# A change to a kernel

A Trainium2 kernel in raw Bass. Each change is traced through the code before it is run; then its result is given, and at the end why.

## The inputs

From the reference program:

~~~python
D_MODEL = 1024
BATCH = 1
SEQ = 1024
DEPTH = 1
PLE_DIM = 256
GRID_W = 64
H_DIFF = 4
DH_DIFF = 64
DV_DIFF = 2 * DH_DIFF
H_NA = 8
DH_NA = 64
WIN_R = 8
WIN_C = 16
N_BUCKETS = 32
MAX_DIST = 128
Q_BLOCK = 128
W_A = H_DIFF * DV_DIFF
W_B = H_NA * DH_NA
D_MIX = W_A + W_B
SPLITS = (
    2 * H_DIFF * DH_DIFF,
    2 * H_DIFF * DH_DIFF,
    W_A,
    W_A,
    W_B,
    W_B,
    W_B,
    W_B,
)
D_IN = sum(SPLITS)
EPS = 1e-6
NEG = -1e30
_first_inputs = first_inputs
_narrow_inputs = first_inputs
DEPTH_2 = 2
SSM_GROUP = 16
N_GROUPS = D_MODEL // SSM_GROUP
SSM_STATE = 64
DT_MIN = 1e-3
DT_MAX = 1e-1
N_HEADS = 8
QK_NOPE = 128
QK_ROPE = 64
V_HEAD = 128
Q_LORA = 384
KV_LORA = 256
ROPE_THETA = 10000.0
SM_SCALE = (QK_NOPE + QK_ROPE) ** -0.5
NEG_INF = -1e30
D_FF = 4 * D_MODEL
N_A_LAYERS = DEPTH_2 // 2
N_B_LAYERS = DEPTH_2 - N_A_LAYERS
DN_ALPHA = (2 * DEPTH_2) ** 0.25
DN_BETA = (8 * DEPTH_2) ** -0.25
LN_EPS = 1e-5
RMS_EPS = 1e-6
_drawn_inputs = setup_inputs
def setup_inputs(seed=0):
    out = dict(first_inputs(seed))
    for name, value in second_inputs(seed + 1).items():
        if name != "x":
            out[name + "_2"] = value
    return out
def setup_inputs(seed=0):
    import zlib
    import numpy as np
    out = dict(_drawn_inputs(seed))
    spreads = {}
    factors = {'ssm_lam_re_2': 8.0,
     'ssm_lam_im_2': 2.829,
     'ssm_log_dt_2': 2.872,
     'ssm_b_re_2': 3.937,
     'ssm_b_im_2': 3.941,
     'ssm_c_re_2': 4.003,
     'ssm_c_im_2': 3.935,
     'kv_norm_g_2': 8.0,
     'q_norm_g_2': 8.0}
    for name, (base, spread) in spreads.items():
        noise = np.random.default_rng([zlib.crc32(name.encode()), seed]).standard_normal(out[name].shape)
        drawn = base * np.exp(spread * noise) if base else spread * noise
        out[name] = __import__('jax').numpy.asarray(drawn.astype(out[name].dtype))
    for name, factor in factors.items():
        out[name] = (out[name] * factor).astype(out[name].dtype)
    return out
~~~

## The kernel

This version passes the check below. Parts that the changes do not touch are left out, as marked.

~~~python
from contextlib import ExitStack
import numpy as np
import concourse.bass as bass
from concourse import mybir
F32 = mybir.dt.float32
F32R = mybir.dt.float32r
I32 = mybir.dt.int32
ALU = mybir.AluOpType
ACT = mybir.ActivationFunctionType
AX_X = mybir.AxisListType.X
P = 128
SEQ = 1024
D = 1024
NT = SEQ // P
KT = D // P
HALF = 512
CH = 256
# ... lines 18 to 20 left out
NEG = -1e30
H_DIFF, DH = 4, 64
H_NA = 8
GRID_W, WIN_R, WIN_C = 64, 8, 16
LAM_INIT = 0.8 - 0.6
PLE = 256
N_GROUPS, GCH, NST = 64, 16, 64
PAIRS = N_GROUPS // 2
CL = 8
NCHK = SEQ // CL
N_HEADS, NOPE, ROPE, VH = 8, 128, 64, 128
Q_LORA, KV_LORA = 384, 256
SM_SCALE = float((NOPE + ROPE) ** -0.5)
D_FF = 4096
FB = 256
INV_2PI = 0.15915494309189535
STRIP_W = SEQ + 7 * P
ROUND_MAGIC = 12582912.0
PI_A, PI_B, PI_C = 6.28125, 0.0019350051879882812, 3.019916050561733e-07
DOWN = 2.0 ** -40
SUM_LIMIT = float(np.finfo(np.float32).max) * DOWN * DOWN
PI_SAFE = 3.1415925
KB = 1024
BASE = 16640
class Pair:
    def __init__(self, hi, lo):
        self.hi, self.lo = hi, lo
    def at(self, *idx):
        return Pair(self.hi[idx], self.lo[idx])
def f32(ap):
    return ap.bitcast(F32)
def mm3(nc, out, a, b, start, stop):
# ... lines 53 to 58 stand in the diff
        self.ps = ctx.enter_context(nc.psum_tensor("banks", [P, 8, HALF], F32))
        self.held = nc.alloc_semaphore(name="held")
        self.ident = self.at("ident", 206, [P, P])
        self.lamneg = self.at("lamneg", 207, [P, 1])
        self.neghalf = self.at("neghalf", 207.0625, [P, 1])
        self.eps = self.at("eps", 207.125, [P, 1])
    def at(self, name, kb, shape, dt=F32):
        self.count += 1
        return self.nc.alloc_sbuf_tensor_at(f"{name}_{self.count}", shape, dt, offset=int(BASE + kb * KB))
    def pair(self, name, kb, shape):
        size = 4 * int(np.prod(shape[1:])) / KB
        return Pair(self.at(name + "_hi", kb, shape, F32R), self.at(name + "_lo", kb + size, shape, F32R))
USED = []
def sems(nc, ctx, prefix, names):
    made = [nc.alloc_semaphore(name=f"{prefix}_{n}") for n in names.split()]
    USED.extend(made)
    return made
def recycle(nc, keep=()):
    nc.all_engine_barrier()
    nc.clear_and_free_semaphores([s for s in USED if s not in keep])
    USED[:] = keep
    nc.all_engine_barrier()
def row_bcast(ap, n=P):
    return ap.partition_broadcast(n)
class RowNorm:
    def __init__(self, nc, chip, tag, gain, shift, x, dst=None, banks=(4, 5, 6, 7)):
        self.nc, self.chip, self.x, self.dst, self.banks = nc, chip, x, dst, banks
        self.params = gain, shift
        self.gtile = chip.at("gain", 196, [P, D])
        self.btile = chip.at("shift", 200, [P, D])
        self.st = chip.at("stats", 206.5, [P, 2, 2, 6])
        self.mv = chip.at("meanvar", 206.625, [P, NT, 2])
# ... lines 91 to 135 left out
    def bank(self, j, q):
# ... lines 137 to 139 left out
    def turn(self, pe, j):
# ... lines 141 to 143 left out
        for q in range(2):
            for k in range(4):
                last = self.nc.tensor.transpose(self.bank(j, q)[:, k * P:(k + 1) * P],
                                                self.x[:, j, (4 * q + k) * P:(4 * q + k + 1) * P], self.chip.ident[:, :])
            last.then_inc(self.turned, 1)
    def high_parts(self, act, j):
        for q in range(2):
            act.wait_ge(self.turned, 2 * j + q + 1)
            self.nc.scalar.activation(self.view(self.dst.hi, j, q), self.bank(j, q).rearrange("p (k c) -> p k c", k=4),
# ... lines 153 to 156 left out
    def low_parts(self, dve, j):
        for q in range(2):
            dve.wait_ge(self.hi, 2 * j + q + 1)
            self.nc.vector.tensor_tensor(self.view(self.dst.lo, j, q), self.bank(j, q).rearrange("p (k c) -> p k c", k=4),
# ... lines 161 to 163 left out
class Stream:
    def __init__(self, nc, chip, ctx, tag, kb, kt, cols, sources, per=1):
# ... lines 166 to 180 left out
    def load_all(self, eng, chunks):
        if not self.begun:
            self.load(eng, 0, first=True)
        with eng.Fori(1, chunks) as n:
# ... lines 185 to 205 left out
    def split_all(self, pool, chunks, done, units):
        self.do_split(pool, 1, 1)
        if chunks > 2:
            with pool.Fori(0, chunks // 2 - 1) as i:
# ... lines 210 to 239 left out
        self.nc, self.chip, self.io = nc, chip, io
# ... lines 241 to 284 left out
UNITS = [(kind, n) for n in range(4) for kind in "DN"]
# ... lines 286 to 291 left out
def stage_mixers(nc, chip, io, ws, x1, x_rows):
    m = Mixers(nc, chip, io)
    NU, STEPS = len(UNITS), NT * len(UNITS)
# ... lines 295 to 302 left out
    def heads_made(u, q):
        return sum(UNITS[e][0] == "N" for e in range(u)) * 2 + q + 1
    def gate_bank(u):
        return 6 if u == NU - 1 else 4
# ... lines 307 to 311 left out
    with ExitStack() as ctx:
# ... lines 313 to 315 left out
        (s_load, s_const, s_ident, s_pad, s_rpb, s_wide, s_bst, s_gl, s_gs, s_xg, s_v, s_e, s_cm, s_bv, s_sed, s_lam) = sems(
            nc, ctx, "mxc", "load const ident pad rpb wide bst gl gs xg v e cm bv sed lam")
        (s_xs, s_xe, s_xp, s_xn, s_xt, s_xh, s_xl) = sems(nc, ctx, "mxn", "xs xe xp xn xt xh xl")
        (s_whi, s_split, s_p, s_pe, s_sq, s_red, s_rp, s_qn, s_qt, s_qh, s_ql) = sems(
            nc, ctx, "mxp", "whi split p pe sq red rp qn qt qh ql")
        (s_strip, s_edge, s_mask, s_maskd, s_colm, s_sc, s_add, s_nm, s_exp, s_dn, s_r, s_a, s_t, s_ta, s_td, s_o,
         s_ss, s_var, s_root, s_out) = sems(
            nc, ctx, "mxa", "strip edge mask maskd colm sc add nm exp dn r a t ta td o ss var root out")
        (s_sig, s_gm, s_gate, s_yt, s_yg, s_yh, s_yl, s_yd, s_back, s_x1, s_nr) = sems(
# ... lines 325 to 340 left out
        def _(sp):
            def weights(piece):
# ... lines 343 to 345 left out
                for h, col in enumerate(columns(c)):
                    sp.dma_start(m.raw[:, k:k + 2, h * P:h * P + P],
                                 w_in[:, k:k + 2, col:col + P]).then_inc(s_win[piece % 4], 16)
# ... lines 349 to 395 left out
            for u in range(NU - 1):
# ... lines 397 to 402 left out
                if u < NU - 2:
                    for t in range(4):
                        weights(4 * (2 * u + 4) + t)
                    sp.wait_ge(s_add, 2 * (NT * u + NT))
                    (strips if UNITS[u][0] == "D" else edges)(UNITS[u][1] + 1)
            sp.wait_ge(s_p, 2 * NT * NU)
            sp.wait_ge(s_split, 8 * NU)
            ws.load(sp, 0, first=True)
            for u in range(NU - 2):
                back(u)
            store(NU - 2)
            back(NU - 2)
            sp.dma_start(x1[:, :, :], x_rows).then_inc(s_x1, 16)
            sp.wait_ge(s_back, 32 * (NU - 1))
            sp.wait_ge(s_x1, 16)
        @block.gpsimd
        def _(pool):
# ... lines 420 to 457 left out
            def grid_bias(n, e):
                if e == 0:
                    pool.wait_ge(s_edge, 32 * (n + 1))
                    if n:
                        pool.wait_ge(s_add, 2 * (NT * (2 * n - 1) + NT))
# ... lines 463 to 472 left out
            nc.gpsimd.memset(chip.ident[:, :], 0.0).then_inc(s_const, 1)
            pool.wait_ge(s_const, 1)
            nc.gpsimd.affine_select(out=chip.ident[:, :], in_=chip.ident[:, :], compare_op=ALU.not_equal, fill=1.0,
# ... lines 476 to 507 left out
            for u in range(NU):
                for t in range(NT):
# ... lines 510 to 512 left out
                    if u < NU - 1 and t < 4:
# ... lines 514 to 516 left out
                    if u < NU - 1:
                        if 4 * (2 * u + 3) + t < 8 * NU:
# ... lines 519 to 523 left out
                    if u == NU - 1 and t == 2:
                        pool.wait_ge(s_out, NT * (NU - 1))
                        ws.do_split(pool, 0, 0)
        @block.tensor
        def _(pe):
            def norm_transposes(j):
# ... lines 530 to 532 left out
                for k in range(KT):
                    last = nc.tensor.transpose(chip.ps[:, 2 * (j % 2) + k // 4, (k % 4) * P:(k % 4 + 1) * P],
                                               m.x[:, j, k * P:k * P + P], chip.ident[:, :])
# ... lines 536 to 540 left out
            def project(n):
# ... lines 542 to 546 left out
                pe.wait_ge(s_pe, n)
# ... lines 548 to 552 left out
            def head_transposes(u, groups):
                pe.wait_ge(s_qn, NT * (u + 1))
                for a in groups:
                    for j in range(4):
                        last = nc.tensor.transpose(chip.ps[:, 4 + a % 2, j * P:(j + 1) * P],
                                                   m.qkn[:, 4 * (a % 2) + j, (a // 2) * P:(a // 2 + 1) * P], chip.ident[:, :])
                    last.then_inc(s_qt, 1)
            passes = ((m.qk.hi, m.qk.hi), (m.qk.hi, m.qk.lo), (m.qk.lo, m.qk.hi))
            def scores(g):
# ... lines 562 to 564 left out
                pe.wait_ge(s_add, 2 * g)
# ... lines 566 to 579 left out
            def out_taken(u, q):
                if UNITS[u][0] == "D":
                    pe.wait_ge(s_yl, 2 * u + q + 1)
                else:
                    pe.wait_ge(s_yg, heads_made(u, q))
            def transposes(g):
# ... lines 586 to 590 left out
                if t == 5 and u < NU - 1:
                    out_taken(u, 0)
                if t >= 6 and u < NU - 1:
# ... lines 594 to 598 left out
                else:
                    pe.wait_ge(s_nr, 2 * grids_before(g) + 2)
                    blocks = [(4 + n // 4, n % 4, p[:, n // 4, (n % 4) * P:(n % 4 + 1) * P]) for n in range(8)]
                    if grid_keys(t)[1] == 5:
                        pe.wait_ge(s_out, g)
                        for e in range(2):
                            nc.tensor.transpose(chip.ps[:, 7, e * P:(e + 1) * P], p[:, e, HALF:HALF + P], chip.ident[:, :])
                for bank, n, src in blocks:
                    last = nc.tensor.transpose(chip.ps[:, bank, n * P:(n + 1) * P], src, chip.ident[:, :])
                    if n == 3:
                        last.then_inc(s_t, 1)
            def values(g):
                u, t = g // NT, g % NT
                pe.wait_ge(s_ta, g + 1)
                pe.wait_ge(s_td, g + 1)
                pe.wait_ge(s_out, g)
                if t == 0:
                    pe.wait_ge(s_pe, 2 * NT * (u + 1))
                if kind_of(g) == "D":
                    for n in range(8):
                        last = nc.tensor.matmul(chip.ps[:, 7, 0:P], m.at[:, g % 2, n * P:(n + 1) * P],
                                                m.vz[:, u % 2, n, 0:P], start=n == 0, stop=n == 7)
                else:
                    first, n, _ = grid_keys(t)
                    for b in range(n):
                        for e in range(2):
                            rows = slice(e * DH, (e + 1) * DH)
                            last = nc.tensor.matmul(chip.ps[rows, 7, 0:P], m.vz[:, u % 2, first + b, rows],
                                                    m.at[:, e, b * P:(b + 1) * P], start=b == 0, stop=b == n - 1)
                last.then_inc(s_o, 1)
            def out_transposes(u, q):
                if UNITS[u][0] == "D":
                    pe.wait_ge(s_out, NT * u + 4 * q + 4)
                else:
                    pe.wait_ge(s_gate, 2 * u + q + 1)
                    if u < NU - 1:
                        pe.wait_ge(s_ta, NT * u + 5 + 5 * q)
                    if u == NU - 1 and q:
                        pe.wait_ge(s_yg, heads_made(u, 0))
                for n in range(4):
# ... lines 639 to 645 stand in the diff
                distance_bias(n)
            pe.wait_ge(s_bv, 4)
            project(0)
            norm_transposes(1)
            norm_transposes(2)
            project(1)
            norm_transposes(3)
            for j in range(2, NT):
                project(j)
                if j + 2 < NT:
                    norm_transposes(j + 2)
                if j == 7:
                    pe.wait_ge(s_const, 2)
                    pe.wait_ge(s_v, 4)
                    nc.tensor.matmul(chip.ps[:, 7, 0:1], m.onerow[:, :], m.lrow[:, :], start=True, stop=True).then_inc(s_cm, 1)
            for n in range(NT, 2 * NT):
                project(n)
                if n == NT + 2:
                    head_transposes(0, (0, 1))
                if n == NT + 4:
                    pe.wait_ge(s_ql, 2)
                    head_transposes(0, (2, 3))
                if n >= NT + 6:
                    scores(n - NT - 6)
            for u in range(NU):
                for t in range(NT):
                    g, n = NT * u + t, 2 * NT * (u + 1) + 2 * t
                    more = u < NU - 1
                    if more:
# ... lines 675 to 685 stand in the diff
                        out_transposes(u, 0)
                    values(g)
                    if t == 1 and u and UNITS[u - 1][0] == "D":
                        out_transposes(u - 1, 1)
                    if t == 4 and UNITS[u][0] == "D":
                        out_transposes(u, 0)
                    if more and t == 5:
                        head_transposes(u + 1, (0, 1))
                    if more and t == 6:
                        pe.wait_ge(s_ql, 4 * (u + 1) + 2)
                        head_transposes(u + 1, (2, 3))
                    if more and t == 7:
# ... lines 698 to 703 stand in the diff
                act.wait_ge(s_xin[j], 16)
                if j:
                    act.wait_ge(s_xs, j)
                nc.scalar.activation(m.xjunk[:, :], m.x[:, j, :], ACT.Square, scale=D ** -0.5,
                                     accum_out=m.ssx[:, j:j + 1]).then_inc(s_xs, 1)
            def norm_hi(j):
                for h in range(2):
                    act.wait_ge(s_xt, 2 * j + h + 1)
                    nc.scalar.activation(m.xt.hi[:, 4 * h:4 * h + 4, j * P:(j + 1) * P],
                                         chip.ps[:, 2 * (j % 2) + h, :].rearrange("p (k c) -> p k c", k=4),
                                         ACT.Copy).then_inc(s_xh, 1)
            def taken(n):
                u, b, j = n // (2 * NT), (n // NT) % 2, n % NT
                act.wait_ge(s_p, n + 1)
                src = chip.ps[:, 6, 0:CH]
                if b:
                    if u == 0 and j == 0:
                        act.wait_ge(s_bst, 16)
                    if u >= 2 and j == 0:
                        if UNITS[u][0] == "D":
                            act.wait_ge(s_out, NT * (u - 1))
                        else:
                            act.wait_ge(s_yt, 2 * (u - 1))
                    nc.scalar.activation(m.vz[:, u % 2, j, :], src, ACT.Copy).then_inc(s_pe, 1)
                    return
                a = NT * u + j
                if a >= 2:
                    act.wait_ge(s_red, a - 1)
                nc.scalar.activation(m.sq[:, a % 2, :, 0:DH], src.rearrange("p (h d) -> p h d", d=DH), ACT.Square,
                                     scale=DH ** -0.5).then_inc(s_sq, 1)
                if j == 0 and u:
                    act.wait_ge(s_qt, 4 * u)
                nc.scalar.activation(m.qkn[:, j, :], src, ACT.Copy).then_inc(s_pe, 1)
# ... lines 737 to 765 left out
            def out_hi(u, q):
                if UNITS[u][0] == "D":
                    act.wait_ge(s_yt, 2 * u + q + 1)
                else:
                    act.wait_ge(s_yg, heads_made(u, q))
                if u < NU - 1:
# ... lines 772 to 812 left out
            for u in range(NU):
                for t in range(NT):
                    g, n = NT * u + t, 2 * NT * (u + 1) + 2 * t
                    more = u < NU - 1
# ... lines 817 to 842 left out
                    elif more:
# ... lines 844 to 851 left out
            out_hi(NU - 1, 1)
        @block.vector
        def _(dve):
# ... lines 855 to 872 left out
            def head_scale(a):
                dve.wait_ge(s_rp, a + 1)
                dve.wait_ge(s_pe, 2 * NT * (a // NT) + a % NT + 1)
# ... lines 876 to 883 left out
            def biased(g):
# ... lines 885 to 893 left out
                for c in range(2):
                    if dense:
                        bias = m.strip[:, (7 - t) * P:(7 - t) * P + SEQ]
                    elif row is None:
# ... lines 898 to 901 left out
                    nc.vector.tensor_tensor_reduce(
                        m.s[:, g % 2, c, 0:w], chip.ps[:, 2 * c:2 * c + 2, :].rearrange("p a n -> p (a n)")[:, 0:w],
                        bias, 1.0, NEG if dense else 2 * NEG, ALU.add, ALU.max, m.mx[:, g % 2, c:c + 1]).then_inc(s_add, 1)
                    dve.wait_ge(s_add, 2 * g + c + 1)
# ... lines 906 to 956 left out
            def gated(u, q):
                if UNITS[u][0] == "N":
# ... lines 959 to 961 left out
                    nc.vector.tensor_tensor(rows, rows, chip.ps[:, gate_bank(u), :], ALU.mult).then_inc(s_yg, 1)
            def out_lo(u, q):
                dve.wait_ge(s_yh, 2 * u + q + 1)
                pair = (m.yst.hi[:, :], m.yst.lo[:, :]) if u < NU - 1 else (
# ... lines 966 to 1009 left out
            for u in range(NU):
                dense = UNITS[u][0] == "D"
                for t in range(NT):
                    g, a = NT * u + t, NT * (u + 1) + 2 * t
                    more = u < NU - 1
# ... lines 1015 to 1027 left out
                    elif kind_of(g + 1) == "N":
# ... lines 1029 to 1056 left out
            gated(NU - 1, 1)
            out_lo(NU - 1, 1)
# ... lines 1059 to 1064 left out
    both, bufs = [], []
# ... lines 1066 to 1072 left out
    ws.both = Pair(*both)
# ... lines 1074 to 1080 left out
class Product:
# ... lines 1082 to 1084 left out
        self.nc, self.chip, self.ws, self.rows, self.x, self.x_scale, self.norm = nc, chip, ws, rows, x, x_scale, norm
# ... lines 1086 to 1110 left out
    def pe(self, pe):
        ps, norm = self.chip.ps, self.norm
        for n in range(2):
            pe.wait_ge(self.ws.split, n + 1)
            for j in range(NT):
                if n:
                    pe.wait_ge(self.added, j + 1)
                elif j % 4 == 0:
# ... lines 1119 to 1145 left out
    def dve(self, dve, between=None):
        def add(u, cols, bank):
            dve.wait_ge(self.mm, u + 1)
            xx = self.x[:, u % NT, cols]
            self.nc.vector.scalar_tensor_tensor(xx, xx, self.x_scale, bank, ALU.mult, ALU.add).then_inc(self.added, 1)
# ... lines 1151 to 1200 left out
def stage_mixer_product(nc, chip, io, ws, yt, x, xt, pt, t, then):
    chunks = D // CH
# ... lines 1203 to 1205 left out
    with ExitStack() as ctx:
        s_mm, s_ev, s_tr, s_v, s_e, s_ap, s_bb, s_cc, s_p, s_pn, s_ph, s_pl, s_t, s_hi, s_lo = sems(
# ... lines 1208 to 1217 left out
        def bank(j, h):
# ... lines 1219 to 1244 left out
        def _(pe):
            def output_rows(c, n, bank):
                for b in range(4):
                    last = nc.tensor.transpose(chip.ps[:, bank, b * P:(b + 1) * P], t.cdup[c][:, 4 * n + b, :],
                                               chip.ident[:, :])
                last.then_inc(s_tr, 1)
            def embeddings(i):
                for j in range(2):
                    for k in range(KP):
                        last = nc.tensor.transpose(p_bank(i)[:, j, k, :], pn[:, (2 * i + j) % 4, k * P:(k + 1) * P],
                                                   chip.ident[:, :])
# ... lines 1256 to 1261 left out
            def turn(j):
                if j >= 2:
                    pe.wait_ge(s_lo, 2 * j - 2)
                pe.wait_ge(s_ev, narrow + j + 1)
                for h in range(2):
                    for k in range(4):
                        last = nc.tensor.transpose(bank(j, h)[:, k * P:(k + 1) * P],
                                                   x[:, j, (4 * h + k) * P:(4 * h + k + 1) * P], chip.ident[:, :])
                    last.then_inc(s_t, 1)
            for u in range(narrow):
# ... lines 1272 to 1274 left out
                if u >= 4:
                    pe.wait_ge(s_ev, u - 3)
                tile(chip.ps[:, u % 4, 0:CH], n, n, j).then_inc(s_mm, 1)
                if u == 5:
                    pe.wait_ge(t.landed, 160)
                    for c in range(2):
                        nc.tensor.transpose(chip.ps[:, 4, c * PAIRS:(c + 1) * PAIRS], t.lam_n[c][:, :],
                                            chip.ident[0:PAIRS, 0:PAIRS]).then_inc(s_tr, 1)
# ... lines 1283 to 1300 left out
            pe.wait_ge(ws.split, chunks)
            for j in range(NT):
                pe.wait_ge(s_ev, narrow + j - 3)
# ... lines 1304 to 1315 left out
        def _(act):
# ... lines 1317 to 1341 left out
            for j in range(NT):
                for h in range(2):
                    act.wait_ge(s_t, 2 * j + h + 1)
                    nc.scalar.activation(columns(xt.hi, j, h), bank(j, h).rearrange("p (k c) -> p k c", k=4),
                                         ACT.Copy).then_inc(s_hi, 1)
        @block.vector
        def _(dve):
            tiles, lows, embedded, ticks = [0], [0], [0], [0]
            def add():
# ... lines 1351 to 1357 left out
                nc.vector.tensor_tensor(xx, xx, by, ALU.add).then_inc(s_ev, 1)
            def low_parts():
                j = lows[0]
                lows[0] += 1
                for h in range(2):
                    dve.wait_ge(s_hi, 2 * j + h + 1)
                    nc.vector.tensor_tensor(columns(xt.lo, j, h), bank(j, h).rearrange("p (k c) -> p k c", k=4),
# ... lines 1365 to 1371 left out
            def turn():
                if tiles[0] > narrow + lows[0] + 1 or (tiles[0] == narrow + NT and lows[0] < NT):
                    low_parts()
                elif embedded[0] < 4 and tiles[0] == (12, 13, 15, 16)[embedded[0]]:
                    embedding_low()
                elif tiles[0] < narrow + NT:
# ... lines 1378 to 1460 left out
    for _ in range(3):
# ... lines 1462 to 1476 left out
            tt(ww, a1, br, ALU.mult)
            tt(r1, uu, ww, ALU.add)
        if k < 6:
            square()
def stage_gated_embedding(nc, chip, io, ws, xt, pt, x, t):
    KP = PLE // P
    chunks = D // CH
    with ExitStack() as ctx:
        s_mm, s_sig, s_pr, s_ev, s_rot = sems(nc, ctx, "ge", "mm sig pr ev rot")
        sig = chip.at("gate", 96, [P, 2, CH])
        tmp = [chip.at(f"rot_tmp{n}", 98 + 2 * n, [P, 512]) for n in range(2)]
        block = ctx.enter_context(nc.Block())
        @block.sync
        def _(sp):
            ws.load(sp, 1)
            for n in range(2, chunks):
                sp.wait_ge(s_mm, NT * (n - 1))
                ws.load(sp, n)
        @block.gpsimd
        def _(pool):
            for n in range(1, chunks):
                ws.do_split(pool, n)
        @block.tensor
        def _(pe):
            for n in range(chunks):
                pe.wait_ge(ws.split, n + 1)
                for j in range(NT):
                    u = n * NT + j
                    if u >= 4:
                        pe.wait_ge(s_ev, u - 3)
                    for src, k0, kn, bank in ((xt, 0, KT, 2 * (u % 4)), (pt, KT, KP, 2 * (u % 4) + 1)):
                        for k in range(kn):
# ... lines 1509 to 1514 stand in the diff
                act.wait_ge(s_mm, u + 1)
                if u >= 2:
                    act.wait_ge(s_pr, u - 1)
                nc.scalar.activation(sig[:, u % 2, :], chip.ps[:, 2 * (u % 4), 0:CH], ACT.Sigmoid).then_inc(s_sig, 1)
        @block.vector
        def _(dve):
            tiles, calls = [0], [0]
            def gated():
                u = tiles[0]
                tiles[0] += 1
                dve.wait_ge(s_sig, u + 1)
                nc.vector.tensor_tensor(sig[:, u % 2, :], sig[:, u % 2, :], chip.ps[:, 2 * (u % 4) + 1, 0:CH],
                                        ALU.mult).then_inc(s_ev, 1)
                dve.wait_ge(s_ev, u + 1)
                xx = x[:, u % NT, (u // NT) * CH:(u // NT + 1) * CH]
                nc.vector.tensor_tensor(xx, xx, sig[:, u % 2, :], ALU.add).then_inc(s_pr, 1)
            def between():
                calls[0] += 1
                if calls[0] % 4 == 0 and tiles[0] < chunks * NT:
                    gated()
            rotations(nc, dve, t, tmp, s_rot, between)
            while tiles[0] < chunks * NT:
                gated()
def stage_s5(nc, chip, io, t, x, y, then):
    NB, PB, GB = 8, 4, 8
    n1 = CL + 1
    with ExitStack() as ctx:
        (s_z, s_q, s_k, s_p, s_pt, s_ptc, s_kt, s_ke, s_ktc, s_tm, s_xb, s_ut, s_uc, s_s, s_h, s_hw, s_y, s_g, s_bb,
         s_sc, s_sr, s_sum) = sems(nc, ctx, "s5", "z q k p pt ptc kt ke ktc tm xb ut uc s h hw y g bb sc sr sum")
        u = [chip.at(f"u{e}", 32 + 4 * e, [P, GB, NCHK]) for e in range(3)]
        tm = [chip.at(f"tm{e}", 44 + 4 * e, [P, GB, P]) for e in range(2)]
# ... lines 1546 to 1610 left out
        def _(pe):
            def tokens(b):
# ... lines 1613 to 1615 left out
                for gg in range(GB):
                    last = nc.tensor.transpose(chip.ps[:, 4 + gg // 4, (gg % 4) * P:(gg % 4 + 1) * P],
                                               xb[:, gg, :, :].rearrange("p j c -> p (j c)"), chip.ident[:, :])
                last.then_inc(s_ut, 1)
            def in_matrix(b):
# ... lines 1621 to 1624 left out
                for c in range(2):
                    for a in range(PB):
                        out = chip.ps[:, 4 + c, a * P:(a + 1) * P]
                        for n, by in ((0, chip.ident), ((2, minus), (1, chip.ident))[c]):
# ... lines 1629 to 1641 left out
                                                start=True, stop=True)
                last.then_inc(s_s, 1)
            def kernels(b):
                pe.wait_ge(s_q, 2 * b + 2)
                pe.wait_ge(s_bb, 2 * b + 2)
                if b:
                    pe.wait_ge(s_ke, b)
                for a in range(PB):
                    for c in range(2):
                        for h in range(2):
                            rows = slice(NST * h, NST * h + NST)
                            last = nc.tensor.matmul(chip.ps[0:GCH, 2 + h, a * P:(a + 1) * P], bbs[b % 2][c][rows, a, :],
                                                    q[b % 3][c][rows, a, 0:CL, :].rearrange("p j c -> p (j c)"),
                                                    start=c == 0, stop=c == 1)
                last.then_inc(s_kt, 1)
            def outputs(b):
                pe.wait_ge(s_tm, 128 * (b + 1))
                pe.wait_ge(s_h, 4 * b + 4)
                if b:
                    pe.wait_ge(s_g, 2 * b)
                else:
                    pe.wait_ge(s_hw, 4)
                for a in range(PB):
                    outs = [chip.ps[:, h, a * P:(a + 1) * P] for h in range(2)]
                    for h in range(2):
                        nc.tensor.matmul(outs[h], u[b % 3][:, 2 * a + h, :], tm[b % 2][:, 2 * a + h, :],
                                         start=True, stop=False)
                    for n in range(4):
                        for h in range(2):
                            rows = slice(NST * h, NST * h + NST)
                            last = nc.tensor.matmul(outs[h], hs[n][rows, a, :],
                                                    q[b % 3][n // 2][rows, a, 1:n1, :].rearrange("p j c -> p (j c)"),
# ... lines 1674 to 1685 stand in the diff
                    tokens(b + 2)
                if b + 1 < NB:
                    chunk_states(b + 1)
                if b + 2 < NB:
# ... lines 1690 to 1695 stand in the diff
                if b:
                    act.wait_ge(s_ut, b)
                nc.scalar.activation(xb[:, :, :, :].rearrange("p g j c -> p j g c"),
                                     x[:, :, b * P:(b + 1) * P].rearrange("p j (g c) -> p j g c", c=GCH),
                                     ACT.Copy).then_inc(s_xb, 1)
            def tokens_out(b):
                act.wait_ge(s_ut, b + 1)
                if b >= 3:
                    act.wait_ge(s_y, b - 2)
                for n in range(2):
                    nc.scalar.activation(u[b % 3][:, 4 * n:4 * n + 4, :].rearrange("p g n -> p (g n)"),
                                         chip.ps[:, 4 + n, :], ACT.Copy).then_inc(s_uc, 1)
            def in_matrix_out(b):
                act.wait_ge(s_pt, b + 1)
                if b:
                    act.wait_ge(s_s, b)
                for c in range(2):
                    nc.scalar.activation(pt[c][:, :, :].rearrange("p a n -> p (a n)"), chip.ps[:, 4 + c, :],
                                         ACT.Copy).then_inc(s_ptc, 1)
            def in_columns(b):
                if b >= 2:
                    act.wait_ge(s_kt, b - 1)
                for c in range(2):
                    nc.scalar.activation(bbs[b % 2][c][:, :, :], pairs(t.bb[c], b), ACT.Copy,
                                         scale=(1.0, -1.0)[c]).then_inc(s_bb, 1)
            def kernels_out(b):
                act.wait_ge(s_kt, b + 1)
                if b:
                    act.wait_ge(s_tm, 128 * b)
                nc.scalar.activation(kt[:, :, :].rearrange("p (a h) n -> p h a n", h=2),
                                     chip.ps[0:GCH, 2:4, :].rearrange("p h (a n) -> p h a n", n=P),
                                     ACT.Copy).then_inc(s_ke, 1)
# ... lines 1728 to 1756 left out
        def _(dve):
# ... lines 1758 to 1805 left out
            nc.vector.tensor_scalar(minus[:, :], chip.ident[:, :], -1.0, None, ALU.mult).then_inc(s_z, 1)
            nc.vector.tensor_tensor(diag[:, :, :], chip.ident[0:GCH, 0:GCH].unsqueeze(1).to_broadcast([GCH, N_GROUPS, GCH]),
# ... lines 1808 to 1834 left out
def stage_glu(nc, block, chip, ws, y, yt, gt, then):
    with ExitStack() as ctx:
# ... lines 1837 to 1858 left out
        def _(pe):
            def turn(n):
                k, h, bank = quad(n)
                if n >= 4:
                    pe.wait_ge(s_tlo, n - 3)
                for j in range(4):
                    last = nc.tensor.transpose(chip.ps[:, bank, j * P:(j + 1) * P],
                                               y[:, 4 * h + j, k * P:(k + 1) * P], chip.ident[:, :])
# ... lines 1867 to 1975 left out
class TermWeights:
    TERMS = 7
    STEPS = 11
    SUM_OF = {2: 3, 3: 1, 4: 2, 6: 4}
    def __init__(self, nc, chip, tag, raw, at, w):
        self.nc, self.held, self.chunks = nc, chip.held, D_FF // FB - 2
# ... lines 1982 to 2004 left out
    def high_part(self, act, n, k, used, count):
# ... lines 2006 to 2009 left out
        act.wait_ge(used, count)
# ... lines 2011 to 2017 left out
    def plain(self, b):
        return self.STEPS * self.chunks + b + 1
    def do_split(self, pool, n, b):
# ... lines 2021 to 2023 left out
        pool.wait_ge(self.hi, self.TERMS * self.chunks + b + 1)
# ... lines 2025 to 2028 left out
def stage_mlp(nc, block, chip, tag, product, w1, w2, xt, x, at1, at2, norm, store=None, latent=None, heads=None):
    first = product.norm
    NB = D_FF // FB
# ... lines 2032 to 2034 left out
    with ExitStack() as ctx:
# ... lines 2036 to 2147 left out
        def _(pe):
# ... lines 2149 to 2164 left out
            def output_unit(n, b, w, bank, begun=False):
                t, c = w // 2, w % 2
                for m in range(M):
                    last = mm3(nc, chip.ps[:, bank, :], slot(t // 4, 2 * m + t % 4 // 2).at(slice(None), slice(t % 2 * P, t % 2 * P + P)),
# ... lines 2169 to 2171 left out
            def rows_so_far(t, bank):
                for c in range(2):
                    nc.tensor.matmul(chip.ps[:, bank + c, :], chip.ident[:, :], x[:, t, c * HALF:(c + 1) * HALF],
                                     start=True, stop=False)
            def seven_products(n, h):
                pe.wait_ge(s_alo, n * 18 + (9 * h + 18))
                for p, operand in enumerate((0, 2, 4, 1, 5, 6, 3)):
                    if h == 0:
                        pe.wait_ge(ws2.split, ws2.done(n, p))
                    for g in range(2):
                        k = 2 * p + g
                        pe.wait_ge(s_acc, n * S2 + (OUTS * h + k + (3 if k < 2 else 1)))
                        rows = slot(h, operand).at(slice(None), slice(g * P, g * P + P))
                        terms = ws2.terms.at(slice(None), p, slice(None))
                        for i, (left, right) in enumerate(((rows.hi, terms.hi), (rows.hi, terms.lo), (rows.lo, terms.hi))):
                            last = nc.tensor.matmul(chip.ps[:, 4 + 2 * (p % 2) + g, :], left, right,
                                                    start=i == 0 and p in (0, 1, 3), stop=i == 2, skip_group_check=True)
                        last.then_inc(s_m2, 1)
            def output_half(n, b, h, at):
                if h == 0:
                    pe.wait_ge(ws2.split, ws2.plain(b))
                pe.wait_ge(s_alo, LOW + (n - NS) * U1 + M * (h + 1))
                for w in range(NT):
                    pe.wait_ge(s_acc, at + (w + 3 if at == Z and w < 2 else w + 1))
                    output_unit(n, b, NT * h + w, 4 + w % 4)
            def outputs_of(j):
                for c in range(2):
                    pe.wait_ge(s_acc, Z + U2 + 2 * j + c + 3)
                    output_unit(NB - 1, 1, 2 * j + c, 6 + c)
            pe.wait_ge(ws1.split, 1)
            pe.wait_ge(product.added, product.narrow + NT - 2)
            pe.wait_ge(first.lo, NT)
            hidden_unit(0, 0, 0)
            first.turn(pe, NT - 2)
            hidden_unit(0, 0, 1)
            first.turn(pe, NT - 1)
            pe.wait_ge(product.added, product.narrow + NT)
# ... lines 2209 to 2214 stand in the diff
                        seven_products(i * 2 + b, h)
                        hidden_half(i * 2 + (b + 1), 1 - b, h)
            output_half(NB - 2, 0, 0, Z)
            hidden_half(NB - 1, 1, 0)
            output_half(NB - 2, 0, 1, Z + NT)
            output_half(NB - 1, 1, 0, Z + U2)
            if latent is None:
                hidden_half(NB - 1, 1, 1)
                pe.wait_ge(s_acc, Z + U2 + NT + 4)
                for t in (4, 5):
                    rows_so_far(t, 2 * t - 4)
                pe.wait_ge(s_alo, LOW + U1 * 2)
                for w in range(NT, U2):
                    output_unit(NB - 1, 1, w, 4 + w % 8 if w < 12 else w - 12, w < 12)
                return
            hidden_unit(NB - 1, 1, M)
            norm.turn(pe, 0)
            hidden_unit(NB - 1, 1, M + 1)
            pe.wait_ge(s_acc, Z + U2 + NT + 4)
            pe.wait_ge(s_sq, U1 * NB + 4)
            for j in range(4):
                pe.wait_ge(norm.lo, 2 * j + 2)
                latent.project(pe, j)
                if j == 0:
                    norm.turn(pe, 1)
                    pe.wait_ge(s_alo, LOW + U1 * 2)
                outputs_of(j + 4)
                norm.turn(pe, j + 2)
            latent.project(pe, 4)
            norm.turn(pe, 6)
            latent.project(pe, 5)
            pe.wait_ge(s_acc, Z + 2 * U2 + 4)
# ... lines 2247 to 2354 left out
        def _(dve):
# ... lines 2356 to 2404 left out
            def add(t, c, bank, at):
                dve.wait_ge(s_m2, at + (S2 + 1))
                xx = x[:, t, c * HALF:(c + 1) * HALF]
                nc.vector.tensor_tensor(xx, xx, chip.ps[:, bank, :], ALU.add).then_inc(s_acc, 1)
# ... lines 2409 to 2488 left out
class Latents:
    WIDTH = (KV_LORA, Q_LORA)
    BANK = (6, 7, 6, 7, 4, 5, 6, 7)
    def __init__(self, nc, chip, io, rows):
        at = chip.at
        self.nc, self.chip, self.io, self.rows = nc, chip, io, rows
# ... lines 2495 to 2511 left out
        self.key_turned, self.key_highs, self.key_lows, self.rotor_made, self.rotor_turned, self.wave_out, self.folded = sems(
# ... lines 2513 to 2615 left out
    def turn(self, pe, j):
# ... lines 2617 to 2620 left out
        bank = self.chip.ps[:, self.BANK[j], :]
        for k in range(Q_LORA // P):
            self.nc.tensor.transpose(bank[:, k * P:(k + 1) * P], self.c[1][:, j, k * P:(k + 1) * P], self.chip.ident[:, :])
        for h in range(2):
            last = self.nc.tensor.matmul(bank[ROPE * h:ROPE * h + ROPE, 3 * P:4 * P], self.krope[:, j, :],
                                         self.chip.ident[:, :], start=True, stop=True)
        last.then_inc(self.turned, 1)
    def high(self, act, j):
        act.wait_ge(self.turned, j + 1)
        bank = self.chip.ps[:, self.BANK[j], :]
        for k in range(Q_LORA // P):
            self.nc.scalar.activation(self.parts(self.cqt.hi[:, k:k + 1, :], j)[:, 0, :], bank[:, k * P:(k + 1) * P],
                                      ACT.Copy, scale=self.gains[:, 2 + k:3 + k]).then_inc(self.highs, 1)
        self.nc.scalar.activation(self.parts(self.kropet.hi, j)[:, 0, :], bank[:, 3 * P:4 * P],
                                  ACT.Copy).then_inc(self.highs, 1)
    def low(self, dve, j):
        bank, v = self.chip.ps[:, self.BANK[j], :], self.nc.vector
        dve.wait_ge(self.highs, 4 * j + 4)
        for k in range(Q_LORA // P):
            hi, lo = (self.parts(t[:, k:k + 1, :], j)[:, 0, :] for t in (self.cqt.hi, self.cqt.lo))
            v.scalar_tensor_tensor(lo, bank[:, k * P:(k + 1) * P], self.gains[:, 2 + k:3 + k], f32(hi),
                                   ALU.mult, ALU.subtract).then_inc(self.lows, 1)
        hi, lo = (self.parts(t, j)[:, 0, :] for t in (self.kropet.hi, self.kropet.lo))
        v.tensor_tensor(lo, bank[:, 3 * P:4 * P], f32(hi), ALU.subtract).then_inc(self.lows, 1)
# ... lines 2645 to 2648 left out
    def turn_keys(self, pe, half):
# ... lines 2650 to 2653 left out
        for k in range(KV_LORA // P):
            for j in range(4):
                last = self.nc.tensor.transpose(self.banked(2 * half + k)[:, j, :],
                                                self.c[0][:, 4 * half + j, k * P:(k + 1) * P], self.chip.ident[:, :])
# ... lines 2658 to 2664 left out
    def keys_low(self, dve, half):
        for k in range(KV_LORA // P):
            dve.wait_ge(self.key_highs, 2 * half + k + 1)
            hi, lo = (self.by_token(t[:, k, :], half) for t in (self.ckvt.hi, self.ckvt.lo))
            self.nc.vector.scalar_tensor_tensor(lo, self.banked(2 * half + k), self.gains[:, k:k + 1], f32(hi),
                                                ALU.mult, ALU.subtract).then_inc(self.key_lows, 1)
    def rotors(self, dve):
# ... lines 2672 to 2674 left out
        for n in range(2):
            self.nc.vector.tensor_tensor(self.fold[:, n * ROPE:(n + 1) * ROPE], self.chip.ident[:, 0:ROPE],
                                         self.chip.ident[:, ROPE:P], ALU.add).then_inc(self.folded, 1)
    def turn_rotors(self, pe):
        pe.wait_ge(self.rotor_made, 4)
        pe.wait_ge(self.lows, 4 * 6)
        for half in range(2):
            for j in range(4):
                last = self.nc.tensor.transpose(self.banked(4 + half)[:, j, :],
                                                self.rotor[:, 4 * half + j, :, :].rearrange("p a r -> p (a r)"),
                                                self.chip.ident[:, :])
# ... lines 2686 to 2735 left out
def stage_attention(nc, block, chip, io, latent, heads, ot, product):
    KQ, KV = Q_LORA // P, KV_LORA // P
    cqt, kropet, wp = latent.cqt, latent.kropet, heads.w
    with ExitStack() as ctx:
# ... lines 2740 to 2798 left out
        def _(pe):
            pe.sem_inc(s_ol, NT)
            def project(bank, w, rows_of, parts_of, half):
                for k in range(parts_of):
                    last = mm3(nc, chip.ps[:, bank, :], w(k), rows_of.at(slice(None), k, cols(half)), k == 0, k == parts_of - 1)
# ... lines 2804 to 2807 left out
                last.then_inc(s_k, 1)
            def rope(h, half):
                pe.wait_ge(heads.split, 2 * h + 2)
                last = project(4 + half, lambda k: wp[1].at(slice(None), k, slice(NOPE, NOPE + P)), cqt, KQ, half)
                last.then_inc(s_rope, 1)
            def nope(h, half):
                last = project(2 + half, lambda k: wp[1].at(slice(None), k, slice(0, NOPE)), cqt, KQ, half)
                last.then_inc(s_nope, 1)
            def folded(h, half):
                pe.wait_ge(s_parts, 2 * h + half + 1)
                nc.tensor.matmul(chip.ps[:, 4 + half, :], fold[:, :], parts[:, cols(half)], start=True, stop=True).then_inc(s_fd, 1)
            def value_tiles(p, half):
                pe.wait_ge(values.split, p + 1)
                for t in range(4 * half, 4 * half + 4):
                    for k in range(KV):
                        last = mm3(nc, chip.ps[:, VALUE_BANK[t // 2], (t % 2) * 2 * P:(t % 2 + 1) * 2 * P],
                                   ckvt.at(slice(None), k, slice(t * P, t * P + P)), values.at(k), k == 0, k == KV - 1)
                    if t % 2:
                        last.then_inc(s_v, 1)
            def scores(h, t):
                w = (t + 1) * P
                for c0 in range(0, w, HALF):
                    n = min(HALF, w - c0)
                    out = chip.ps[:, 2 * (t % 2) + c0 // HALF, 0:n]
                    own = c0 + n == w
                    mm3(nc, out, qt.at(slice(None), slice(t * P, t * P + P)), kt.at(slice(None), slice(c0, c0 + n)), True, False)
                    nc.tensor.matmul(out, qrt[:, t * P:t * P + P], kropet.hi[:, 0, c0:c0 + n], start=False, stop=False)
                    last = nc.tensor.matmul(out, qrt[:, t * P:t * P + P], kropet.lo[:, 0, c0:c0 + n],
                                            start=False, stop=not own)
                    if own:
                        last = nc.tensor.matmul(out[:, n - P:n], ident_r[:, :], mask_r[:, :], start=False, stop=True)
                last.then_inc(s_sc, 1)
# ... lines 2840 to 2845 stand in the diff
                keys(0, half)
            pe.wait_ge(s_round, 2)
            pe.wait_ge(latent.folded, 2)
            pe.wait_ge(latent.wave_out, 4)
            for h in range(N_HEADS):
                rope(h, 0)
                if h:
                    turn_rows(h - 1, NT - 1)
                rope(h, 1)
                nope(h, 0)
                folded(h, 0)
                nope(h, 1)
                if h % 2 == 0:
                    pe.wait_ge(s_ol, h * NT + NT)
                    value_tiles(h // 2, 0)
                pe.wait_ge(s_kl, 2 * h + 2)
                pe.wait_ge(s_ql, 2 * h + 1)
                pe.wait_ge(s_rl, 2 * h + 1)
                scores(h, 0)
                scores(h, 1)
                folded(h, 1)
                if h % 2 == 0:
                    pe.wait_ge(s_ql, 2 * h + 2)
                    value_tiles(h // 2, 1)
                for t in range(NT):
                    pe.wait_ge(s_ex, h * NT + t + 1)
                    for n in range(t + 1):
                        last = nc.tensor.transpose(chip.ps[:, 4 + n // 4, (n % 4) * P:(n % 4 + 1) * P],
                                                   s[:, t % 2, n * P:(n + 1) * P], chip.ident[:, :])
                    last.then_inc(s_t, 1)
                    if t + 2 == 4:
                        pe.wait_ge(s_ql, 2 * h + 2)
# ... lines 2878 to 2882 left out
                    elif h + 1 < N_HEADS:
# ... lines 2884 to 2902 left out
        def _(act):
            act.wait_ge(s_mask, 2)
            nc.scalar.activation(mask_r[:, :], mask[:, :], ACT.Copy).then_inc(s_round, 1)
            nc.scalar.activation(ident_r[:, :], chip.ident[:, :], ACT.Copy).then_inc(s_round, 1)
# ... lines 2907 to 3018 left out
        chip = Chip(nc, ctx)
# ... lines 3020 to 3042 left out
        after = chip.pair("h2t", 0, [P, KT, SEQ])
        latent, heads = Latents(nc, chip, io, after), HeadWeights(nc, chip, io)
# ... lines 3045 to 3058 left out
def shape_constants():
# ... lines 3060 to 3064 left out
    col = np.where((c[None, :] >= start[:, None]) & (c[None, :] < start[:, None] + WIN_C), 0.0, NEG)
    mask = np.tile(col, (2, 1)).astype(np.float32)
# ... lines 3067 to 3103 left out
~~~

## The check

Each version is built for the chip and then run in the instruction-level simulator with its race detector on. The run must end, and the outputs must be finite and agree with the reference within bounds. A version can fail by a data race, a semaphore race, a deadlock, NaN or inf, wrong values, a read of memory that it has not written, or a refusal by the build. The simulator fills memory that was never written with NaN and refuses most reads of bytes that still belong to an earlier tile. The race detector takes semaphore waits and drains, with what follows from them, as order. Queue order serves between TensorE's matmuls and transposes, except in the row-tile case below; on another engine it does not order a compute instruction's write after an earlier compute instruction's read, whatever the distance. It also counts as data races, when nothing orders them, two engines on one PSUM bank and 32-partition quadrant, reads included; two matmuls from different row tiles of one tiling mode into one bank and quadrant; and two Pool instructions in which different Q7 cores both read or both write the same 16 partitions, the cores being counted from each operand's start partition. A wait on an engine's compute instruction covers its earlier compute instructions. Most reads of SBUF or PSUM bytes last written under another tensor's name are refused, padding included.

## Change 1, to the kernel above

~~~diff
--- before.py
+++ after.py
@@ -53,6 +53,9 @@
     nc.tensor.matmul(out, a.hi, b.hi, start=start, stop=False)
     nc.tensor.matmul(out, a.hi, b.lo, start=False, stop=False)
     return nc.tensor.matmul(out, a.lo, b.hi, start=False, stop=stop)
+def stay_awake(nc, chip, bank, count, col=0):
+    for _ in range(count):
+        nc.tensor.matmul(chip.ps[:, bank, col:col + P], chip.ident[:, :], chip.ident[:, :], start=True, stop=True)
 class Chip:
     def __init__(self, nc, ctx):
         self.nc, self.ctx, self.count = nc, ctx, 0
@@ -639,7 +642,16 @@
                     src = m.yu[:, 4 * q + n, :] if UNITS[u][0] == "D" else m.vz[:, u % 2, 4 * q + n, P:2 * P]
                     last = nc.tensor.transpose(chip.ps[:, gate_bank(u), n * P:(n + 1) * P], src, chip.ident[:, :])
                 last.then_inc(s_yt, 1)
+            def keep_going(t, count):
+                if t == 0:
+                    pe.wait_ge(s_pe, 2 * NT * NU)
+                if t == 5:
+                    pe.wait_ge(s_yg, heads_made(NU - 1, 0))
+                if t == 7:
+                    pe.wait_ge(s_add, 2 * NT * NU)
+                stay_awake(nc, chip, 0 if t == 7 else 6, count)
             pe.wait_ge(s_ident, 1)
+            stay_awake(nc, chip, 7, 24)
             norm_transposes(0)
             pe.wait_ge(s_load, 32)
             for n in range(4):
@@ -675,11 +687,15 @@
                         project(n)
                         if t == 7:
                             scores(g + 1)
+                    else:
+                        keep_going(t, 3)
                     transposes(g)
                     if t < 6:
                         scores(g + 2)
                     if more:
                         project(n + 1)
+                    elif t < 6:
+                        keep_going(t, 2)
                     if t == 1 and u and UNITS[u - 1][0] == "N":
                         out_transposes(u - 1, 1)
                     if t == 4 and UNITS[u][0] == "N":
@@ -698,6 +714,7 @@
                         scores(g + 2)
                     if t == 6 and not more:
                         out_transposes(u, 1)
+            stay_awake(nc, chip, 0, 8)
         @block.scalar
         def _(act):
             def row_squares(j):
@@ -1509,6 +1526,8 @@
                             last = mm3(nc, chip.ps[:, bank, 0:CH], src.at(slice(None), k, slice(j * P, j * P + P)),
                                        ws.bufs[n % 2].at(slice(None), k0 + k, slice(None)), k == 0, k == kn - 1)
                     last.then_inc(s_mm, 1)
+            pe.wait_ge(s_ev, chunks * NT - 3)
+            stay_awake(nc, chip, 0, 9)
         @block.scalar
         def _(act):
             for u in range(chunks * NT):
@@ -1674,12 +1693,15 @@
                                                     start=False, stop=n == 3)
                 last.then_inc(s_y, 1)
             tokens(0)
+            stay_awake(nc, chip, 0, 12)
             in_matrix(0)
             tokens(1)
             chunk_states(0)
             in_matrix(1)
             kernels(0)
             for b in range(NB + 1):
+                if b == NB:
+                    stay_awake(nc, chip, 4, 10)
                 if b:
                     outputs(b - 1)
                 if b + 2 < NB:
@@ -1690,6 +1712,7 @@
                     in_matrix(b + 2)
                 if b + 1 < NB:
                     kernels(b + 1)
+            stay_awake(nc, chip, 4, 10)
         @block.scalar
         def _(act):
             def by_chunk(b):
@@ -2209,6 +2232,7 @@
             pe.wait_ge(first.lo, 2 * NT)
             hidden_unit(0, 0, 2)
             hidden_unit(0, 0, 3)
+            stay_awake(nc, chip, 4, 8)
             with pe.Fori(0, NB // 2 - 1) as i:
                 for b in range(2):
                     for h in range(2):
@@ -2840,6 +2864,8 @@
             def turn_rows(h, t):
                 pe.wait_ge(s_rows, h * NT + t + 1)
                 nc.tensor.transpose(chip.ps[:, 6 + t % 2, P:2 * P], rows[:, t % 2, :], chip.ident[:, :]).then_inc(s_ot, 1)
+            pe.wait_ge(latent.key_lows, 2)
+            stay_awake(nc, chip, 0, 18)
             pe.wait_ge(latent.key_lows, 4)
             pe.wait_ge(latent.lows, 4 * NT)
             for half in range(2):
~~~

### Trace

1. The hunks, in order.
- New `stay_awake`: `count` matmuls of `chip.ident` by `chip.ident` into `chip.ps[:, bank, col:col + P]`, `start=True, stop=True`, no semaphore.
- Mixers PE: `keep_going(t, count)` waits on `s_pe`, `s_yg`, `s_add` and writes bank 6 (bank 0 at t = 7). 24 matmuls go into bank 7 after `s_ident`.
- Mixers loop, last unit: `keep_going(t, 3)` before `transposes(g)`, `keep_going(t, 2)` after it for t < 6.
- Mixers end: 8 into bank 0.
- Gated embedding end: a wait on `s_ev`, 9 into bank 0.
- S5: 12 into bank 0 after `tokens(0)`, 10 into bank 4 at `b == NB`.
- S5 end: 10 into bank 4.
- MLP: 8 into bank 4 before the `Fori`.
- Attention: a wait on `key_lows` 2, 18 into bank 0.

2. Operands. `ident` is fp32 [128, 128] in SBUF and the output is 128 fp32 columns of one bank; `rows_so_far` uses `chip.ident` as a matmul operand in that form. `affine_select` finishes `ident`, and the first new read follows `pe.wait_ge(s_ident, 1)`. The Trainium skill, "PSUM — Partial Sum Buffer", states that matmuls start and complete in program order, and that a first matmul clears the written-bits of the whole bank on the quadrants it writes. So each call needs no other engine on the bank and no open group in it.

3. Mixers start, bank 7. This is the first stage. The next bank 7 write shown is the `s_cm` matmul, and its reader follows `s_cm`. A later engine-attached increment by the PE covers the 24 matmuls. No access to bank 7 precedes them.

4. `keep_going`, with u = 7, which is ("N", 3), so `gate_bank(7)` = 6.
- t = 0: `s_pe` >= 2·8·8 = 128. `taken(n)` for n = 0..127 gives one increment each, after reading bank 6. In the b = 0 branch the Square comes before the incrementing Copy on ACT and is covered. Bank 6 is free.
- t = 1: `out_transposes(6, 1)` writes `gate_bank(6)` = 4, not 6.
- t = 4: both calls come before `out_transposes(7, 0)`, which then writes bank 6.
- t = 5: `heads_made(7, 0)`: units 1, 3, 5 are N, so 3·2 + 1 = 7. The seventh `s_yg` is `gated(7, 0)`, `tensor_tensor(rows, rows, chip.ps[:, gate_bank(u), :], ...)`. For an N unit `out_taken` and the passing `u == NU - 1 and q` wait both use `s_yg`, so this is the release of the bank.
- Can that wait block? It now sits before `transposes(61)`. `gated(7, 0)` needs `s_yt` 15, issued at t = 4, plus left-out lines. Its place in the DVE queue (lines 1015 to 1056) is left out. The passing code waited for the same value only at t = 6.
- t = 6: 3 matmuls into bank 6 come before `out_transposes(7, 1)`. `elif t < 6` stops a second call after that.
- t = 7: `s_add` >= 128. `biased(g)` increments twice for g = 0..63, so 128 means all score reads of banks 0 to 3 are done. `scores(63)` was issued at t = 5. Bank 0 is free here and for the 8 at the end. Bank 6, still read by `gated(7, 1)`, is avoided.

5. Gated embedding. chunks = 4, so u runs 0..31 and the wait is `s_ev` >= 29. Bank 0 is `2 * (u % 4)` for u % 4 = 0, last at u = 28. ACT reads it and increments `s_sig` to 29. `gated` for u = 28 waits `s_sig` 29 and then increments `s_ev` to 29. The wait therefore orders the write after the last read of bank 0.

6. S5 start, bank 0. Banks 0 and 1 are written by `outputs(b)`, first at b = 0, much later. Reads of the previous stage need a wait or a barrier before these writes; `recycle` has `all_engine_barrier`, but the call site is left out. The bank of `chunk_states` is also left out. `chunk_states(0)` comes after these 12 matmuls on the PE, so its readers follow them.

7. S5 at `b == NB`, bank 4. The last writes are `tokens(7)` and `in_matrix(7)` at b = 5. Are the ACT reads ordered before the new write?
- `tokens_out(7)` reads banks 4 and 5. `in_matrix(7)` overwrites them, so a left-out wait must already exist there.
- `in_matrix_out(7)` increments `s_ptc`. `chunk_states(7)` at b = 6 consumes `pt` and so needs `s_ptc` 16; that line is left out.
- `kernels(7)` waits `s_ke` 7, and `outputs(6)` waits `s_tm` 896.
No later PE write goes to bank 4 here but the final 10. The open group of `outputs(7)` is in banks 0 and 1 and starts afterwards. The final 10 meet the same state. Whether `then` starts another stage's use of bank 4 inside this block is not printed.

8. MLP, bank 4, 8 matmuls before the loop. The written-bits first: `seven_products` uses `start=i == 0 and p in (0, 1, 3)` with bank `4 + 2 * (p % 2) + g`. At p = 0, g = 0 it starts bank 4 afresh, so the identity left there is overwritten.

9. Now the readers of bank 4 in that stage. `RowNorm` defaults to `banks=(4, 5, 6, 7)`, and `first.turn(pe, 6)` and `first.turn(pe, 7)` write them. `pe.wait_ge(first.lo, 2 * NT)` stands above the new call: `low_parts` increments `self.lo` twice per j, giving 16, and each `low_parts` follows `high_parts` through `self.hi`. All norm reads are done. `pe.wait_ge(product.added, product.narrow + NT)` covers the product's adds.
The first `seven_products` waits `s_acc` >= 3 at k = 0 (bank 4, h = 0, n = 0), and the new call has no such wait. What do those first counts mark? `output_half` with `at == Z` and `outputs_of` show offsets of 3 or 4 carried throughout, which fits an initial credit or early DVE work. The lines that increment `s_acc` early are left out. The banks of `hidden_unit` are left out too; it runs between units that use 4 to 7 for outputs. No printed line reads bank 4 in this window.

10. Attention, bank 0. `turn_keys` writes `self.banked(2 * half + k)`, indices 0..3. `keys_low` increments `key_lows` once per k, after waiting `key_highs`. Value 2 means half 0 is done: `banked(0)` and `banked(1)` have been read by ACT and DVE. If `banked(n)` is bank n, which `banked(4 + half)` after `lows` 24 and `BANK` entries 4, 5 support, bank 0 is free while half 1 uses banks 2 and 3. `BANK` holds only 4 to 7. The added wait is weaker than the `key_lows` 4 wait below it, so it adds no cycle.

11. Weighing. Every printed reader of a newly written bank is ordered by a wait: steps 4, 5, 7, 9 and 10. No open accumulation group is hit. The riskiest access is the MLP write to bank 4, closed on the printed lines by `pe.wait_ge(first.lo, 2 * NT)`; the unseen meaning of `s_acc` 3 leaves a possible race. Next come the earlier `s_yg` wait at t = 5, a possible deadlock, and the unseen barrier before S5. None is shown by a printed line, so the forecast is a pass.

Verdict before the run: it passes the check (chance of passing: 66 in 100).

### Result

The version passed the check. It also gave the right result on a Trainium2 chip.

## Why change 1 passed

A near version failed with a data race:

~~~text
PsumBankConflict: PSUM bank conflict (core 0): PE WRITE(banks) and the earlier Activation READ(banks) both use PSUM bank 6, partitions 0-31, and nothing orders them: the earlier instruction is Activation instruction #515 and engine PE is only synchronized with Activation instructions through #513.
Prior Instruction I-8269 : ACT Activation wait:S[mxp_p]>=128 out=[dt.float32@vz_29_77_set+3840:[[4096, 128], [1, 256]]] in=[dt.float32@banks_set+3072:[[4096, 128], [1, 256]], 0, 1, 0] func=ActivationFunctionType.Copy  update:S[mxp_pe]++1
[cut]
~~~

From that version to this one:

~~~diff
--- before.py
+++ after.py
@@ -643,4 +643,12 @@
                     last = nc.tensor.transpose(chip.ps[:, gate_bank(u), n * P:(n + 1) * P], src, chip.ident[:, :])
                 last.then_inc(s_yt, 1)
+            def keep_going(t, count):
+                if t == 0:
+                    pe.wait_ge(s_pe, 2 * NT * NU)
+                if t == 5:
+                    pe.wait_ge(s_yg, heads_made(NU - 1, 0))
+                if t == 7:
+                    pe.wait_ge(s_add, 2 * NT * NU)
+                stay_awake(nc, chip, 0 if t == 7 else 6, count)
             pe.wait_ge(s_ident, 1)
             stay_awake(nc, chip, 7, 24)
@@ -681,5 +689,5 @@
                             scores(g + 1)
                     else:
-                        stay_awake(nc, chip, 6, 3)
+                        keep_going(t, 3)
                     transposes(g)
                     if t < 6:
@@ -687,6 +695,6 @@
                     if more:
                         project(n + 1)
-                    else:
-                        stay_awake(nc, chip, 6, 2)
+                    elif t < 6:
+                        keep_going(t, 2)
                     if t == 1 and u and UNITS[u - 1][0] == "N":
                         out_transposes(u - 1, 1)
@@ -707,5 +715,5 @@
                     if t == 6 and not more:
                         out_transposes(u, 1)
-            stay_awake(nc, chip, 6, 8)
+            stay_awake(nc, chip, 0, 8)
         @block.scalar
         def _(act):
~~~

The rule comes from the check and from the Trainium skill, "PSUM — Partial Sum Buffer": two engines on one bank and quadrant can collide when nothing orders them, and the check counts that as a race. The `stay_awake` matmuls write real banks, so each call needs the bank's last reader, where there is one, behind a wait or a barrier.

The tightest place is bank 6 in the last mixers unit. `taken(n)` reads `chip.ps[:, 6, 0:CH]` on ScalarE and increments `s_pe`. While `more` holds, `project(n)` waits `pe.wait_ge(s_pe, n)` before it writes. In the last unit no `project` follows, so that wait is gone.

The near version called `stay_awake(nc, chip, 6, 3)` there with no wait. Its message names the earlier access, I-8269: a Copy into `vz` that waits `mxp_p` >= 128. That is `taken(127)`, whose wait is n + 1. The PE write is cut from the message. It is one of the two `stay_awake` calls into bank 6 at t = 0: the kernel without them passes, both stand before `values(g)`, and `values(g)` waits `s_pe` 128 for everything after it.

`keep_going` closes this with `pe.wait_ge(s_pe, 2 * NT * NU)`, which is 128, the increment of that Copy. The `s_yg` wait at t = 5, the `elif t < 6` and the move to bank 0 behind `s_add` 128 keep the later calls off the reads of `gated`; dropping them alone was not run.

The trace in hindsight. The forecast was right. Step 4 decided it: at t = 0 it matched `s_pe` >= 128 to the last read of bank 6, the pair that failed in the near version. Steps 6, 7, 9 and 10 rested on left-out lines or guesses: the barrier before S5 and the bank of `chunk_states`, the `s_ptc` 16 wait, the meaning of `s_acc` 3, and `banked(n)` as bank n. The pass shows that no race arose at these places, not that each guess is right; it also rules out the possible deadlock from the earlier `s_yg` wait in step 4. Step 11 ranked the MLP write to bank 4 as riskiest; the only failure on record lies at bank 6 in the mixers.

To carry over. When filler matmuls take the place of real ones in a loop's last trip, list the waits that the real ones carried and check that each filler write comes after a wait that covers its bank's last ScalarE or VectorE reader.
